# A change to a kernel

A Trainium2 kernel in raw Bass. Each change is traced through the code before it is run; then its result is given, and at the end why.

## The inputs

From the reference program:

~~~python
D_MODEL = 1024
BATCH = 1
SEQ = 512
DEPTH = 1
DEC_BATCH = 1
DEC_SEQ = 2048
PAST_LEN = 128
GRID_W = 64
GLA_HEADS = 4
GLA_DK = 64
GLA_DV = 128
GLA_LOWRANK = 16
GLA_TAU = 16.0
GLA_CHUNK = 64
NA_HEADS = 8
NA_DH = 64
NA_WIN_R = 8
NA_WIN_C = 16
NA_QBLOCK_C = 16
NA_BAND_C = 32
MIX_W = GLA_HEADS * GLA_DV + NA_HEADS * NA_DH
D_FF = 2816
CONV_W = 3
LN_EPS = 1e-5
RMS_EPS = 1e-6
DEEPNORM_ALPHA = (2.0 * DEPTH) ** 0.25
DEEPNORM_BETA = (8.0 * DEPTH) ** -0.25
IN_SIZES = (GLA_HEADS * GLA_DK, GLA_HEADS * GLA_DK, GLA_HEADS * GLA_DV, GLA_HEADS * GLA_DV,
            2 * GLA_LOWRANK, NA_HEADS * NA_DH, NA_HEADS * NA_DH, NA_HEADS * NA_DH)
IN_W = sum(IN_SIZES)
kernel_name = 'hymba_gla_natten_deepnorm_encoder'
_drawn_inputs = setup_inputs
def setup_inputs(seed: int = 0) -> dict:
    key = jax.random.key(seed)
    ks = jax.random.split(key, 24)
    nrm = lambda k, shape, scale: jax.random.normal(k, shape, jnp.float32) * scale
    gain = lambda k, shape: 1.0 + 0.02 * jax.random.normal(k, shape, jnp.float32)
    return {
        'x_prompt': nrm(ks[0], (BATCH, SEQ, D_MODEL), 1.0),
        'x_sample': nrm(ks[1], (DEC_BATCH, DEC_SEQ, D_MODEL), 1.0),
        'ln_in_g': gain(ks[2], (D_MODEL,)),
        'ln_in_b': nrm(ks[3], (D_MODEL,), 0.02),
        'w_in': nrm(ks[4], (DEPTH, D_MODEL, IN_W), D_MODEL ** -0.5),
        'gla_gate_w_fwd': nrm(ks[5], (DEPTH, GLA_LOWRANK, GLA_HEADS * GLA_DK), GLA_LOWRANK ** -0.5),
        'gla_gate_b_fwd': nrm(ks[6], (DEPTH, GLA_HEADS * GLA_DK), 0.1),
        'gla_gate_w_bwd': nrm(ks[7], (DEPTH, GLA_LOWRANK, GLA_HEADS * GLA_DK), GLA_LOWRANK ** -0.5),
        'gla_gate_b_bwd': nrm(ks[8], (DEPTH, GLA_HEADS * GLA_DK), 0.1),
        'gla_norm_g': gain(ks[9], (DEPTH, GLA_DV)),
        'na_rpb': nrm(ks[10], (DEPTH, NA_HEADS, 2 * NA_WIN_R - 1, 2 * NA_WIN_C - 1), 0.1),
        'w_out': nrm(ks[11], (DEPTH, MIX_W, D_MODEL), DEEPNORM_BETA * MIX_W ** -0.5),
        'ln1_g': gain(ks[12], (DEPTH, D_MODEL)),
        'ln1_b': nrm(ks[13], (DEPTH, D_MODEL), 0.02),
        'w_up': nrm(ks[14], (DEPTH, D_MODEL, 2 * D_FF), D_MODEL ** -0.5),
        'conv_w': nrm(ks[15], (DEPTH, CONV_W, 2 * D_FF), CONV_W ** -0.5),
        'conv_b': nrm(ks[16], (DEPTH, 2 * D_FF), 0.02),
        'w_down': nrm(ks[17], (DEPTH, D_FF, D_MODEL), DEEPNORM_BETA * D_FF ** -0.5),
        'ln2_g': gain(ks[18], (DEPTH, D_MODEL)),
        'ln2_b': nrm(ks[19], (DEPTH, D_MODEL), 0.02),
    }
def setup_inputs(seed=0):
    import zlib
    import numpy as np
    out = dict(_drawn_inputs(seed))
    spreads = {}
    factors = {'gla_gate_w_fwd': 3.559,
     'gla_gate_b_fwd': 8.0,
     'gla_gate_w_bwd': 3.74,
     'gla_gate_b_bwd': 8.0,
     'gla_norm_g': 8.0,
     'na_rpb': 8.0,
     'ln1_g': 2.77,
     'conv_b': 6.759,
     'ln2_g': 8.43,
     'ln2_b': 8.253,
     'ln1_b': 6.307}
    for name, (base, spread) in spreads.items():
        noise = np.random.default_rng([zlib.crc32(name.encode()), seed]).standard_normal(out[name].shape)
        drawn = base * np.exp(spread * noise) if base else spread * noise
        out[name] = __import__('jax').numpy.asarray(drawn.astype(out[name].dtype))
    for name, factor in factors.items():
        out[name] = (out[name] * factor).astype(out[name].dtype)
    return out
~~~

## The kernel

This version passes the check below. Parts that the changes do not touch are left out, as marked.

~~~python
from contextlib import ExitStack
import concourse.bass as bass
from concourse import mybir
import numpy as np
ALU = mybir.AluOpType
ACT = mybir.ActivationFunctionType
F32 = mybir.dt.float32
F32R = mybir.dt.float32r
I32 = mybir.dt.int32
AX_X = mybir.AxisListType.X
P = 128
D = 1024
KC = D // P
T_PROMPT, T_SAMPLE = 512, 2048
TOK = T_PROMPT + T_SAMPLE
BLK = 512
NBLK = TOK // BLK
TPB = BLK // P
NT = TOK // P
GLA_H, DK, DV, LOWRANK, TAU, CHUNK = 4, 64, 128, 16, 16.0, 64
NCHUNK = TOK // CHUNK
NA_H, DH = 8, 64
GRID_W, WIN_R, WIN_C, QB_C, BAND = 64, 8, 16, 16, 32
D_FF = 2816
FC = D_FF // P
LN_EPS, RMS_EPS = 1e-5, 1e-6
ALPHA = 2.0 ** 0.25
MASKED = -1e30
START = 1
UNITS = 4
# ... lines 31 to 39 left out
def three_pass(pe, out, lhs, rhs, first, last, skip=False):
# ... lines 41 to 45 left out
    def __init__(self, nc, ctx, stage, cleared=False):
        self.nc, self.ctx, self.stage, self.cleared = nc, ctx, stage, cleared
        self.sems = []
    def sb(self, name, shape, dt=F32):
        return self.ctx.enter_context(self.nc.sbuf_tensor(f"{self.stage}_{name}", shape, dt))
    def ps(self, name, shape, dt=F32):
        return self.ctx.enter_context(self.nc.psum_tensor(f"{self.stage}_{name}", shape, dt))
    def sem(self, name):
        if self.cleared:
            return self.nc.alloc_semaphore(name=f"{self.stage}_{name}")
        self.sems.append(self.ctx.enter_context(self.nc.semaphore(f"{self.stage}_{name}")))
        return self.sems[-1]
# ... lines 58 to 70 left out
VG_W = 2 * P
XRING, WRING, RAWS, TILES = 6, 10, 3, 8
TURN_AHEAD, LOAD_AHEAD = 3, 5
GT = TPB
SEQS = ((0, T_PROMPT // CHUNK), (T_PROMPT // CHUNK, NCHUNK))
CPB = BLK // CHUNK
IN_AT = {0: [45, 53, 61, 69, 77], 1: [49, 57, 65, 73, 81], 2: [109, 113, 117, 121, 125], 3: [129, 133, 137, 141, 145]}
OUT_AT = {0: [96, 99, 102, 105, 108], 1: [112, 116, 120, 124, 128], 2: [144, 148, 152, 155, 158],
          3: [160, 163, 166, 169, 172]}
TAIL = 4
def project_gla(nc, x, ln_g, ln_b, w_pass, w_lr, w_gate, b_gate, norm_g, ident_in, causal_in,
                rpb_pad, xln, xt_s, qk_s, lr_s, kq_s, tok_v, tok_g, tok_nv, rpb_rep, mix_hi, mix_lo):
    ins = sorted(((h, b) for h in range(GLA_H) for b in range(NBLK)), key=lambda hb: IN_AT[hb[0]][hb[1]])
# ... lines 84 to 116 left out
    with nc.cleanup_on_exit(), ExitStack() as ctx:
        st = Store(nc, ctx, "front", cleared=True)
# ... lines 119 to 129 left out
        stats, agg = st.sb("stats", [P, TILES, 2, 6]), st.sb("agg", [P, TILES, 2])
        std, rstd = (st.sb(n, [P, TILES]) for n in ("std", "rstd"))
        eps, rms_eps = st.sb("eps", [P, 1]), st.sb("rms_eps", [P, 1])
# ... lines 133 to 152 left out
        acc = st.ps("acc", [P, UNITS, BLK])
        bank = st.ps("bank", [P, 4, BLK])
        ps_z, ps_k, ps_u = bank[:, 0, :], bank[:, 1, :], bank[:, 2:4, :]
        ps_f, ps_b, ps_o, ps_w = (bank[:, i, :] for i in range(4))
        consts_in, gains_in, consts_set = st.sem("consts_in"), st.sem("gains_in"), st.sem("consts_set")
# ... lines 158 to 402 left out
            def root(T):
                act.wait_ge(measured, 2 * (T + 1))
                act.activation(std[:, T % TILES:T % TILES + 1], agg[:, T % TILES, 1:2], ACT.Sqrt,
                               bias=eps[:, 0:1]).then_inc(rooted, 1)
            def split(m):
                act.wait_ge(w_in[m % RAWS], 16 * (m // RAWS + 1))
                w_place_free(act, m)
                act.activation(w[:, m % WRING, 0, :], raw[:, m % RAWS, :], ACT.Copy).then_inc(w_hi, 1)
# ... lines 411 to 419 left out
            def evict(n, u):
                blk = n // KC
                if u < UNITS - 1:
                    act.wait_ge(acc_done, blk * (UNITS - 1) + u + 1)
                else:
                    act.wait_ge(stepped, n + 1)
                need(act, out_stored[u], 16 * stored_by(blk))
                if blk in VG_BLOCKS:
                    act.activation(out[:, u, VG_W:], acc[:, u, VG_W:], ACT.Silu).then_inc(gated, 1)
                else:
                    act.activation(out[:, u, :], acc[:, u, :], ACT.Copy).then_inc(copied[u], 1)
# ... lines 431 to 533 left out
        def _(dve):
            def measure(T):
                s = T % TILES
                dve.wait_ge(x_in[s], 16 * (T // TILES + 1))
                for half in range(2):
                    ins_ = dve.bn_stats(stats[:, s, half, :], region[:, s, half * BLK:(half + 1) * BLK])
                ins_.then_inc(measured, 1)
                dve.wait_ge(measured, 2 * T + 1)
                dve.bn_aggr(agg[:, s, :], stats[:, s].rearrange("p h s -> p (h s)")).then_inc(measured, 1)
# ... lines 543 to 552 left out
            def split(m):
                dve.wait_ge(w_hi, m + 1)
                dve.tensor_tensor(w[:, m % WRING, 1, :], raw[:, m % RAWS, :], w[:, m % WRING, 0, :].bitcast(F32),
                                  ALU.subtract).then_inc(w_lo, 1)
# ... lines 557 to 564 left out
            def evict(n, u):
                blk = n // KC
                if blk in VG_BLOCKS:
                    dve.wait_ge(gated, VG_BLOCKS.index(blk) * UNITS + u + 1)
                else:
                    dve.wait_ge(acc_done, blk * (UNITS - 1) + u + 1)
                need(dve, out_stored[u], 16 * stored_by(blk))
                width = VG_W if blk in VG_BLOCKS else BLK
                dve.tensor_copy(out[:, u, 0:width], acc[:, u, 0:width]).then_inc(copied[u], 1)
# ... lines 574 to 656 left out
            for n in range(-1, STEPS):
# ... lines 658 to 668 left out
                if p == 0:
                    if n + TURN_AHEAD < PER_PASS:
                        slice_lo(n + TURN_AHEAD)
                    if b + 1 < NBLK and kc < TPB:
                        T = (b + 1) * TPB + kc
# ... lines 674 to 838 left out
ROWS_U = BLK // GRID_W
# ... lines 840 to 842 left out
BIAS_ROWS, BIAS_COLS = 16, 48
# ... lines 844 to 848 left out
TABLE_ROWS = 48
# ... lines 850 to 852 left out
PARTS = ((8, 4, 12, 4), (20, 0, 16, 12), (36, 0, 12, 16), (0, 4, 8, 20))
# ... lines 854 to 857 left out
N_WRING, N_XRING, N_AHEAD, N_S = 12, 8, 6, 4
# ... lines 859 to 870 left out
def natten(nc, xt_s, w_pair, tok_v, rpb_rep, col_mask, row_mask, ident_in, mix_hi, mix_lo):
# ... lines 872 to 878 left out
    with nc.cleanup_on_exit(), ExitStack() as ctx:
        st = Store(nc, ctx, "near", cleared=True)
        ident = st.sb("ident", [P, P])
        cmask, rmask = st.sb("cmask", [P, 3, BAND]), st.sb("rmask", [P, TABLE_ROWS])
        bias = st.sb("bias", [P, 2, BIAS_ROWS, BIAS_COLS])
        table = st.sb("table", [P, 2, 3, TABLE_ROWS, BAND])
# ... lines 885 to 895 left out
        acc = st.ps("acc", [P, 3, BLK])
# ... lines 897 to 899 left out
        consts_in, bias_in = st.sem("consts_in"), st.sem("bias_in")
# ... lines 901 to 1018 left out
            def split(m):
                act.wait_ge(w_in[m % RAWS], 16 * (m // RAWS + 1))
                w_place_free(act, m)
                act.activation(w[:, m % N_WRING, 0, 0:P], raw[:, m % RAWS, 0:P], ACT.Copy, scale=DH ** -0.5)
                act.activation(w[:, m % N_WRING, 0, P:], raw[:, m % RAWS, P:], ACT.Copy).then_inc(w_hi, 1)
            def evict(n):
                B, b = n // KC, where(n)[1]
                act.wait_ge(acc_done, B + 1)
                act.activation(q[:, 0, b, :].rearrange("p (b a c) -> p a b c", b=NQB, c=QB_C),
                               acc[:, (2 * B) % 3, :].rearrange("p (a b c) -> p a b c", b=NQB, c=QB_C), ACT.Copy).then_inc(qk_hi, 1)
                act.wait_ge(stepped, n + 1)
                act.activation(k[:, 0, b * BLK:(b + 1) * BLK], acc[:, (2 * B + 1) % 3, :], ACT.Copy).then_inc(qk_hi, 1)
# ... lines 1031 to 1061 left out
            def split(m):
                dve.wait_ge(w_hi, m + 1)
                hi = w[:, m % N_WRING, 0, :].bitcast(F32)
                dve.scalar_tensor_tensor(w[:, m % N_WRING, 1, 0:P], raw[:, m % RAWS, 0:P], DH ** -0.5, hi[:, 0:P],
                                         ALU.mult, ALU.subtract)
                dve.tensor_tensor(w[:, m % N_WRING, 1, P:], raw[:, m % RAWS, P:], hi[:, P:], ALU.subtract).then_inc(w_lo, 1)
            def evict(n):
                B, b = n // KC, where(n)[1]
                dve.wait_ge(qk_hi, 2 * B + 1)
                order = "p (b a c) -> p a b c"
                dve.tensor_tensor(q[:, 1, b, :].rearrange(order, b=NQB, c=QB_C),
                                  acc[:, (2 * B) % 3, :].rearrange("p (a b c) -> p a b c", b=NQB, c=QB_C),
                                  q[:, 0, b, :].bitcast(F32).rearrange(order, b=NQB, c=QB_C), ALU.subtract).then_inc(qk_lo, 1)
                dve.wait_ge(qk_hi, 2 * B + 2)
                dve.tensor_tensor(k[:, 1, b * BLK:(b + 1) * BLK], acc[:, (2 * B + 1) % 3, :],
                                  k[:, 0, b * BLK:(b + 1) * BLK].bitcast(F32), ALU.subtract).then_inc(qk_lo, 1)
# ... lines 1078 to 1125 left out
        def _(pe):
# ... lines 1127 to 1155 left out
            def turn(j):
                groups = UNITS_NA[jobs[j][1]][1]
                if j == 0:
                    pe.wait_ge(consts_in, 48)
                for side in range(2):
                    pe.wait_ge(p_done, 2 * j + side + 1)
                    need(pe, pt_dve if side else pt_act, j)
                    for g in range(groups):
                        mm = pe.transpose(ps_t[:, side, g * P:(g + 1) * P], s[:, j % N_S, side, g * P:(g + 1) * P], ident[:])
                    mm.then_inc(t_done, 1)
            def weigh_values(j):
# ... lines 1167 to 1177 left out
                for g in range(groups):
                    for side in range(2):
                        mm = pe.matmul(ps_o[half_of(side), cb * P:(cb + 1) * P], v[:, first + g, cb, half_of(side)],
# ... lines 1181 to 1191 left out
HALF = D // 2
EDGE = 2
NBANK = 4
NW = 4
NRAW = 2
NGK = KC
GK_AHEAD = 6
UNITS_UP = 2 * FC
# ... lines 1200 to 1205 stand in the diff
    for b in range(NBLK):
        table += [(UP, b, u) for u in range(UNITS_UP)]
        if b + 1 < NBLK:
            table += [(MIX, b + 1, j) for j in range(SLOTS_MIX)]
        table += [(DOWN, b, j) for j in range(SLOTS_DOWN)]
    return table
def trunk(nc, xln, mix_hi, mix_lo, w_out, w_up, w_down, wo_s, wu_s, wd_s, conv, ln1_g, ln1_b, ln2_g, ln2_b, ident_in,
          x1, y_all):
    table = slot_table()
    place = {key: n for n, key in enumerate(table)}
    fresh = [b == 0 for _, b, _ in table]
# ... lines 1217 to 1227 left out
    with ExitStack() as ctx:
        st = Store(nc, ctx, "trunk")
# ... lines 1230 to 1237 left out
        gain1, shift1 = st.sb("gain1", [P, D]), st.sb("shift1", [P, D])
        gain2, shift2 = st.sb("gain2", [P, D]), st.sb("shift2", [P, D])
        cw = st.sb("cw", [P, FC, 2, 4])
        ident = st.sb("ident", [P, P])
# ... lines 1242 to 1250 stand in the diff
        acc = raw[:].rearrange("p a (b n) -> p a b n", b=2)
        y_last = g[0:1, 0:2, :].rearrange("p a n -> p (a n)")
        ps_h = st.ps("ps_h", [P, NBANK, BLK])
        ps_f = st.ps("ps_f", [P, TPB, HALF])
        consts_in, consts_set = st.sem("consts_in"), st.sem("consts_set")
        raw_in = [st.sem(f"raw_in_{i}") for i in range(NRAW)]
        w_in = [st.sem(f"w_in_{i}") for i in range(NW)]
        w_stored = [st.sem(f"w_stored_{i}") for i in range(NW)]
        m_in = [st.sem(f"m_in_{kc}") for kc in range(KC)]
        w_used = st.sem("w_used")
        split_hi, split_lo = st.sem("split_hi"), st.sem("split_lo")
        h_out = st.sem("h_out")
        edge_set, edge_saved, conv_step = st.sem("edge_set"), st.sem("edge_saved"), st.sem("conv_step")
        silu_done, g_done = st.sem("silu_done"), st.sem("g_done")
        gk_hi, gk_lo, gk_used = st.sem("gk_hi"), st.sem("gk_lo"), st.sem("gk_used")
        f_done, added = st.sem("f_done"), st.sem("added")
# ... lines 1267 to 1273 stand in the diff
        last_step, last_silu, acc_step = st.sem("last_step"), st.sem("last_silu"), st.sem("acc_step")
# ... lines 1275 to 1281 stand in the diff
        def evicted(b, stage):
# ... lines 1283 to 1290 stand in the diff
            at = T_PROMPT - 1 + (b - 1) * BLK + t * P
            skip = int(b == 1 and t == 0)
            return slice(at + skip, at + P), skip
        def tok(b, t):
            return slice(b * BLK + t * P, b * BLK + (t + 1) * P)
        def ring_free(eng, n):
            if n >= NW:
# ... lines 1298 to 1303 stand in the diff
            if b == LAST and stage == DOWN and j >= NW:
                eng.wait_ge(acc_step, 4 * (j - NW + 1))
            if b == 1:
                first = place[stage, 0, j]
                eng.wait_ge(w_stored[first % NW], 16 * (store_no[first] + 1))
            src = (wo_s, wu_s, wd_s)[stage][j]
            eng.dma_start(w[:, n % NW].bitcast(F32), src).then_inc(w_in[n % NW], 16)
# ... lines 1311 to 1330 left out
        def _(sp):
# ... lines 1332 to 1344 left out
            for n, (stage, b, j) in enumerate(table):
                if fresh[n]:
# ... lines 1347 to 1349 left out
                    src = (w_out, w_up, w_down)[stage][j]
                    sp.dma_start(raw[:, fi % NRAW], src).then_inc(raw_in[fi % NRAW], 16)
# ... lines 1352 to 1355 left out
                    if n == 5:
                        sp.dma_start(gain1[:], ln1_g.partition_broadcast(P)).then_inc(consts_in, 16)
# ... lines 1358 to 1365 stand in the diff
                    if n % 2 == 0:
                        load_split(sp, n)
                if stage == UP and b < LAST and 10 <= j < 10 + KC:
                    load_m(b + 1, j - 10)
        @block.gpsimd
        def _(pool):
            def load_rows(b, stage, t):
# ... lines 1373 to 1379 left out
                else:
                    rows, skip = out_rows(b, t)
# ... lines 1382 to 1391 left out
            def store_x1(b, t):
                pool.wait_ge(ln1_step, (b * TPB + t + 1) * 3)
                pool.dma_start(x1[tok(b, t), :], y[:, t, :]).then_inc(x1_stored[t], 16)
            def finish(b, t):
                k = b * TPB + t
                pool.wait_ge(centred, k + 1)
                pool.tensor_tensor(y[:, t, :], y[:, t, :], gain2[:], ALU.mult).then_inc(gained, 1)
                pool.wait_ge(gained, 2 * k + 1)
                pool.tensor_tensor(y[:, t, :], y[:, t, :], shift2[:], ALU.add).then_inc(gained, 1)
# ... lines 1401 to 1411 stand in the diff
                        finish(b - 1, t)
                if b < LAST:
                    for t in range(TPB):
                        load_rows(b + 1, MIX, t)
                    for t in range(TPB):
                        store_x1(b + 1, t)
                for t in range(TPB):
# ... lines 1419 to 1431 stand in the diff
        @block.scalar
        def _(act):
            def split(n):
                fi = fresh_no[n]
                act.wait_ge(raw_in[fi % NRAW], 16 * (fi // NRAW + 1))
# ... lines 1437 to 1444 stand in the diff
            def turn_out(b, t):
# ... lines 1446 to 1452 stand in the diff
                i, at = c % 2, 1 if b == 0 else EDGE
                act.wait_ge(w_used, place[UP, b, u] + 1)
                need(act, g_done, b * FC + c - 1)
# ... lines 1456 to 1459 left out
                act.activation(tt[:, i, s, :], ps_h[:, u % NBANK, :], ACT.Identity, bias=tap[:, 3:4],
                               scale=tap[:, at:at + 1]).then_inc(h_out, 1)
# ... lines 1462 to 1464 left out
            def split_g(b, r):
                k = r % FC
                act.wait_ge(g_done, b * FC + k + 1)
                gk_free(act, b, r)
                act.activation(m[:, 0, r % NGK, :], g[:, k, :], ACT.Copy).then_inc(gk_hi, 1)
            act.wait_ge(consts_set, 5)
            split(0)
            split(1)
            for n, (stage, b, j) in enumerate(table):
                ahead(n)
# ... lines 1475 to 1486 stand in the diff
                of, steps = gk_steps(stage, b, j)
                for r in steps:
                    split_g(of, r)
                if stage == DOWN:
                    if j == 0:
                        if b < LAST:
                            root(b + 1, MIX)
                        else:
                            act.wait_ge(last_step, 4)
# ... lines 1496 to 1511 stand in the diff
                fi = fresh_no[n]
                dve.wait_ge(split_hi, fi + 1)
# ... lines 1514 to 1537 stand in the diff
                    ins = measure(b, stage, 1, t)
                ins.then_inc(stats_done, 1)
                dve.wait_ge(stats_done, k + 1)
                for t in range(TPB):
                    ins = dve.bn_aggr(agg[:, t, :], stats[:, t].rearrange("p h s -> p (h s)"))
                ins.then_inc(var_done, 1)
# ... lines 1544 to 1547 left out
            def inverse(b, stage):
                k = norms(b, stage)
                dve.wait_ge(std_done, k + 1)
                dve.reciprocal(rstd[:], std[:]).then_inc(rstd_done, 1)
            def centre(b, stage, t, sem):
                dve.wait_ge(rstd_done, norms(b, stage) + 1)
                dve.tensor_scalar(y[:, t, :], y[:, t, :], agg[:, t, 0:1], rstd[:, t:t + 1],
                                  ALU.subtract, ALU.mult).then_inc(sem, 1)
# ... lines 1556 to 1563 stand in the diff
                dve.tensor_tensor(y[:, t, :], y[:, t, :], shift1[:], ALU.add).then_inc(ln1_step, 1)
            def turn_out(b, t):
                for half in range(2):
# ... lines 1567 to 1573 stand in the diff
                if b:
                    e = ((b - 1) * FC + c) * 2 + s
                    need(dve, edge_saved, e + 1 - 2 * FC if b > 1 else 0)
                    need(dve, conv_step, (b * UNITS_UP + 2 * c + s - 4) * 2 + 2)
                    dve.tensor_copy(hb[:, c % 2, s, 0:EDGE], carry[:, c, s, :]).then_inc(edge_set, 1)
            def product(b, c):
                i = c % 2
                dve.wait_ge(silu_done, b * FC + c + 1)
                dve.wait_ge(conv_step, (b * UNITS_UP + 2 * c + 2) * 2)
# ... lines 1583 to 1627 left out
            def last_rows(j):
                n = place[DOWN, LAST, j]
                half, pair = divmod(j, SLOTS_DOWN // 2)
                dve.wait_ge(w_in[n % NW], 16 * load_no[n])
                for i in range(2):
                    for hl in range(2):
# ... lines 1634 to 1636 left out
                        dve.scalar_tensor_tensor(a, w[:, n % NW, hl, i * HALF:(i + 1) * HALF].bitcast(F32),
                                                 last_g[:, 2 * pair + i:2 * pair + i + 1], a,
                                                 ALU.mult, ALU.add).then_inc(acc_step, 1)
            dve.memset(eps[:], LN_EPS).then_inc(consts_set, 1)
            dve.memset(ones[:], 1.0).then_inc(consts_set, 1)
            dve.memset(carry[:], 0.0).then_inc(consts_set, 1)
            dve.memset(hb[:, :, :, 0:1], 0.0).then_inc(consts_set, 1)
            dve.memset(hb[:, :, :, BLK + 1:BLK + 2], 0.0).then_inc(consts_set, 1)
            dve.wait_ge(consts_set, 5)
            split(0)
# ... lines 1647 to 1659 stand in the diff
                        statistics(b - 1, DOWN)
                    if b and 4 <= j < 4 + TPB:
                        if j == 4:
                            inverse(b - 1, DOWN)
                        centre(b - 1, DOWN, j - 4, centred)
                    up(b, j)
                    if j == UNITS_UP - 1:
                        product(b, FC - 1)
# ... lines 1668 to 1681 stand in the diff
                    if b < LAST:
                        if j == 0:
                            inverse(b + 1, MIX)
# ... lines 1685 to 1690 left out
                            last_product()
                        last_rows(j)
                    if j == SLOTS_DOWN // 2 - 1:
# ... lines 1694 to 1731 stand in the diff
                if fresh[n]:
                    pe.wait_ge(split_lo, fresh_no[n] + 1)
# ... lines 1734 to 1748 stand in the diff
                if u == 0:
                    pe.wait_ge(xt_lo, (b + 1) * TPB * 2)
                if u >= NBANK:
                    pe.wait_ge(h_out, b * UNITS_UP + u - NBANK + 1)
                for kc in range(KC):
                    cols = slice(kc * P, (kc + 1) * P)
                    mm = three_pass(pe, ps_h[:, u % NBANK, :], (w[:, n % NW, 0, cols], w[:, n % NW, 1, cols]),
# ... lines 1756 to 1759 left out
            def add_to(n, t, i, lhs, first, last, ps=ps_f):
                cols, out = slice(t * P, (t + 1) * P), slice(i * HALF, (i + 1) * HALF)
                return three_pass(pe, ps[:, t, :], (lhs[0][:, cols], lhs[1][:, cols]),
                                  (w[:, n % NW, 0, out], w[:, n % NW, 1, out]), first, last)
            def mix(n, b, j):
                half, pair = divmod(j, SLOTS_MIX // 2)
# ... lines 1766 to 1769 left out
                for t, i in ([(t, i) for t in range(TPB) for i in range(2)] if closing else
# ... lines 1771 to 1774 left out
                    mm = add_to(n, t, i, (m[:, 0, k], m[:, 1, k]), k == 0, k == KC - 1, ps_h if half and b == 0 else ps_f)
# ... lines 1776 to 1778 left out
            def down(n, b, j):
                half, pair = divmod(j, SLOTS_DOWN // 2)
                closing = pair == SLOTS_DOWN // 2 - 1
                for t, i in ([(t, i) for t in range(TPB) for i in range(2)] if closing else
# ... lines 1783 to 1785 left out
                    if t == 0:
                        pe.wait_ge(gk_lo, b * 2 * FC + r + 1)
                    if k == 0:
                        bank_free(b, DOWN, half, t)
                    mm = add_to(n, t, i, (m[:, 0, r % NGK], m[:, 1, r % NGK]), k == 0, k == FC - 1)
                    if i == 0 and t == TPB - 1:
                        mm.then_inc(gk_used, 1)
# ... lines 1793 to 1818 stand in the diff
    xln, x1 = scratch("xln", TOK, D), scratch("x1", TOK, D)
    xt_s, qk_s = scratch("xt_s", NBLK, KC, P, 2, BLK), scratch("qk_s", GLA_H, P, TOK)
    lr_s, kq_s = scratch("lr_s", 4 * LOWRANK, TOK), scratch("kq_s", GLA_H, NBLK, P, 2, BLK)
    tok_v, tok_g, tok_nv = (scratch(n, TOK, UNITS * P) for n in ("tok_v", "tok_g", "tok_nv"))
# ... lines 1823 to 1836 left out
    cut = np.cumsum([GLA_H * DK, GLA_H * DK, GLA_H * DV, GLA_H * DV, 2 * LOWRANK, NA_H * DH, NA_H * DH])
    gq, gk, gv, gg, glr, nq, nk, nv = np.split(w, cut, axis=1)
    by_head = np.stack([gq.reshape(D, GLA_H, DK), gk.reshape(D, GLA_H, DK)], axis=2).reshape(D, UNITS * P)
    half = GLA_H * DV // 2
# ... lines 1841 to 1877 left out
    y_all = nc.dram_tensor("y_all", (TOK, D), F32, kind="ExternalOutput").ap()
# ... lines 1879 to 1882 left out
~~~

## The check

Each version is built for the chip and then run in the instruction-level simulator with its race detector on. The run must end, and the outputs must be finite and agree with the reference within bounds. A version can fail by a data race, a semaphore race, a deadlock, NaN or inf, wrong values, a read of memory that it has not written, or a refusal by the build. The simulator fills memory that was never written with NaN and refuses most reads of bytes that still belong to an earlier tile.

## Change 1, to the kernel above

~~~diff
--- before.py
+++ after.py
@@ -1200,6 +1200,7 @@
 SLOTS_MIX = 2 * KC // 2
 SLOTS_DOWN = FC
 MIX, UP, DOWN = range(3)
+MIX_GROUP, DOWN_GROUP = NW, 3
 S0_TOK = T_PROMPT
 def slot_table():
     table = [(MIX, 0, half * (SLOTS_MIX // 2) + pair) for pair in range(SLOTS_MIX // 2) for half in range(2)]
@@ -1242,9 +1243,8 @@
         carry = st.sb("carry", [P, FC, 2, EDGE])
         stats, agg = st.sb("stats", [P, TPB, 2, 6]), st.sb("agg", [P, TPB, 2])
         std, rstd, eps = st.sb("std", [P, TPB]), st.sb("rstd", [P, TPB]), st.sb("eps", [P, 1])
-        offset = st.sb("offset", [P, TPB])
         stats_last, agg_last = st.sb("stats_last", [1, 2, 6]), st.sb("agg_last", [1, 2])
-        std_last, rstd_last, offset_last = (st.sb(f"{n}_last", [1, 1]) for n in ("std", "rstd", "offset"))
+        std_last, rstd_last = (st.sb(f"{n}_last", [1, 1]) for n in ("std", "rstd"))
         last_t = st.sb("last_t", [P, 2, 2, FC])
         last_g = st.sb("last_g", [P, FC])
         ones = st.sb("ones", [P, 1])
@@ -1267,7 +1267,9 @@
         y_in = [st.sem(f"y_in_{t}") for t in range(TPB)]
         stats_done, var_done, std_done, rstd_done = (st.sem(n) for n in ("stats_done", "var_done", "std_done", "rstd_done"))
         ln1_step, centred, gained = st.sem("ln1_step"), st.sem("centred"), st.sem("gained")
-        centre_set, end_gained = st.sem("centre_set"), st.sem("end_gained")
+        tile_done, tile_stats, tile_var = st.sem("tile_done"), st.sem("tile_stats"), st.sem("tile_var")
+        tile_std, tile_rstd, end_gained = st.sem("tile_std"), st.sem("tile_rstd"), st.sem("end_gained")
+        late_in = st.sem("late_in")
         x1_stored = [st.sem(f"x1_stored_{t}") for t in range(TPB)]
         y_stored = [st.sem(f"y_stored_{t}") for t in range(TPB)]
         tr_done, xt_hi, xt_lo = st.sem("tr_done"), st.sem("xt_hi"), st.sem("xt_lo")
@@ -1275,7 +1277,10 @@
         last_sum, last_in, last_out = st.sem("last_sum"), st.sem("last_in"), st.sem("last_out")
         block = ctx.enter_context(nc.Block())
         LAST = NBLK - 1
+        MIX_CLOSES, DOWN_CLOSES = SLOTS_MIX - MIX_GROUP, SLOTS_DOWN - DOWN_GROUP
         EVICTS = 2 * TPB
+        END_ORDER = (0, 1, TPB, 2, 3)
+        MIX_LAST = SLOTS_MIX - 1
         def need(eng, sem, value):
             if value > 0:
                 eng.wait_ge(sem, value)
@@ -1283,8 +1288,10 @@
             if stage == MIX:
                 return EVICTS * (2 * b - 1 if b else 0)
             return EVICTS * (2 * b + (2 if b < LAST else 1))
+        def rows_in(b, stage):
+            return evicted(b, stage) // EVICTS
         def norms(b, stage):
-            return evicted(b, stage) // EVICTS
+            return rows_in(b, stage) - 1
         def out_rows(b, t):
             if b == 0:
                 return slice(t * P, (t + 1) * P), 0
@@ -1298,6 +1305,10 @@
                 eng.wait_ge(w_used, n - NW + 1)
                 if fresh[n - NW]:
                     eng.wait_ge(w_stored[n % NW], 16 * (store_no[n - NW] + 1))
+        def turn_bank(b, t, half):
+            if b == 0:
+                return (ps_f, ps_h)[half][:, t, :]
+            return ps_h[:, 2 * (t % 2) + half, :]
         def load_split(eng, n):
             stage, b, j = table[n]
             ring_free(eng, n)
@@ -1358,8 +1369,9 @@
                         sp.dma_start(shift1[:], ln1_b.partition_broadcast(P)).then_inc(consts_in, 16)
                         sp.dma_start(ident[:], ident_in).then_inc(consts_in, 16)
                         sp.dma_start(cw[:], conv).then_inc(consts_in, 16)
-                        sp.dma_start(gain2[:], ln2_g.partition_broadcast(P)).then_inc(consts_in, 16)
-                        sp.dma_start(shift2[:], ln2_b.partition_broadcast(P)).then_inc(consts_in, 16)
+                    if n == SLOTS_MIX + 4:
+                        sp.dma_start(gain2[:], ln2_g.partition_broadcast(P)).then_inc(late_in, 16)
+                        sp.dma_start(shift2[:], ln2_b.partition_broadcast(P)).then_inc(late_in, 16)
                 else:
                     while unstored:
                         store_fresh(unstored.pop(0))
@@ -1401,11 +1413,12 @@
                 pool.wait_ge(gained, 2 * k + 2)
                 rows, skip = out_rows(b, t)
                 pool.dma_start(y_all[rows, :], y[skip:P, t, :]).then_inc(y_stored[t], 16)
+            pool.wait_ge(w_used, 1)
             for t in range(TPB):
                 load_rows(0, MIX, t)
-            pool.wait_ge(consts_in, 96)
             for t in range(TPB):
                 store_x1(0, t)
+            pool.wait_ge(late_in, 32)
             for b in range(NBLK):
                 if b:
                     for t in range(TPB):
@@ -1419,13 +1432,12 @@
                     load_rows(b, DOWN, t)
             pool.wait_ge(gk_lo, LAST * 2 * FC + FC + 2)
             pool.dma_start(y_last, x1[TOK - 1:TOK, :]).then_inc(last_in, 16)
-            finish(LAST, 0)
-            for i, t in enumerate(range(1, TPB)):
-                rows, skip = out_rows(LAST, t)
-                pool.wait_ge(end_gained, 2 * (i + 1))
-                pool.dma_start(y_all[rows, :], y[:, t, :]).then_inc(y_stored[t], 16)
-            pool.wait_ge(end_gained, 2 * TPB)
-            pool.dma_start(y_all[TOK - 1:TOK, :], y_last).then_inc(last_out, 16)
+            for i in END_ORDER:
+                pool.wait_ge(end_gained, 2 * (END_ORDER.index(i) + 1))
+                if i < TPB:
+                    pool.dma_start(y_all[out_rows(LAST, i)[0], :], y[:, i, :]).then_inc(y_stored[i], 16)
+                else:
+                    pool.dma_start(y_all[TOK - 1:TOK, :], y_last).then_inc(last_out, 16)
             for t in range(TPB):
                 pool.wait_ge(y_stored[t], 16 * NBLK)
             pool.wait_ge(last_out, 16)
@@ -1437,8 +1449,11 @@
                 ring_free(act, n)
                 act.activation(w[:, n % NW, 0], raw[:, fi % NRAW], ACT.Copy).then_inc(split_hi, 1)
             def ahead(n):
-                if n + 2 < len(table) and fresh[n + 2]:
+                if n + 2 < len(table) and fresh[n + 2] and n not in (MIX_LAST - 1, MIX_LAST):
                     split(n + 2)
+            def tile_root(i, std_of, agg_of, eps_of):
+                act.wait_ge(tile_var, i + 1)
+                act.activation(std_of, agg_of[:, 1:2], ACT.Sqrt, bias=eps_of).then_inc(tile_std, 1)
             def root(b, stage):
                 act.wait_ge(var_done, norms(b, stage) + 1)
                 act.activation(std[:], agg[:, :, 1], ACT.Sqrt, bias=eps[:, 0:1]).then_inc(std_done, 1)
@@ -1446,7 +1461,7 @@
                 for half in range(2):
                     act.wait_ge(tr_done, (b * TPB + t) * 2 + half + 1)
                     act.activation(xt[:, 0, half * 4:half * 4 + 4, t * P:(t + 1) * P],
-                                   ps_h[:, 2 * (t % 2) + half, :].rearrange("p (c n) -> p c n", n=P),
+                                   turn_bank(b, t, half).rearrange("p (c n) -> p c n", n=P),
                                    ACT.Copy).then_inc(xt_hi, 1)
             def up(b, u):
                 c, s = divmod(u, 2)
@@ -1475,12 +1490,19 @@
                 load = n + NW - 1
                 if load < len(table) and load % 2 and not fresh[load]:
                     load_split(act, load)
+                if n == MIX_LAST:
+                    for t in range(TPB):
+                        tile_root(t, std[:, t:t + 1], agg[:, t, :], eps[:, 0:1])
+                        if t == 2:
+                            turn_out(0, 0)
+                    turn_out(0, 1)
+                    split(MIX_LAST + 1)
+                    turn_out(0, 2)
+                    turn_out(0, 3)
+                    split(MIX_LAST + 2)
                 if stage == UP:
                     if b == 0 and j == 0:
-                        root(0, MIX)
-                        for t in range(TPB):
-                            turn_out(0, t)
-                        act.wait_ge(consts_in, 96)
+                        act.wait_ge(consts_in, 64)
                     if b and j == 3:
                         root(b - 1, DOWN)
                     up(b, j)
@@ -1496,16 +1518,11 @@
                             act.activation(last_t[:, 1, 0, :], last_t[:, 0, 0, :], ACT.Silu).then_inc(last_silu, 1)
                     if b < LAST and 2 <= j < 2 + TPB:
                         turn_out(b + 1, j - 2)
-            for t in range(TPB):
-                act.wait_ge(var_done, 2 * NBLK - 1 + t + 1)
-                act.activation(std[:, t:t + 1], agg[:, t, 1:2], ACT.Sqrt, bias=eps[:, 0:1]).then_inc(std_done, 1)
-                act.wait_ge(centre_set, t + 1)
-                act.activation(y[:, t, :], y[:, t, :], ACT.Identity, bias=offset[:, t:t + 1],
-                               scale=rstd[:, t:t + 1]).then_inc(centred, 1)
-            act.wait_ge(var_done, 2 * NBLK - 1 + TPB + 1)
-            act.activation(std_last[:], agg_last[:, 1:2], ACT.Sqrt, bias=eps[0:1, 0:1]).then_inc(std_done, 1)
-            act.wait_ge(centre_set, TPB + 1)
-            act.activation(y_last, y_last, ACT.Identity, bias=offset_last[:], scale=rstd_last[:]).then_inc(centred, 1)
+            for i in END_ORDER:
+                if i < TPB:
+                    tile_root(TPB + END_ORDER.index(i), std[:, i:i + 1], agg[:, i, :], eps[:, 0:1])
+                else:
+                    tile_root(TPB + END_ORDER.index(i), std_last[:], agg_last[:], eps[0:1, 0:1])
         @block.vector
         def _(dve):
             def split(n):
@@ -1514,24 +1531,51 @@
                 dve.tensor_tensor(w[:, n % NW, 1], raw[:, fi % NRAW], w[:, n % NW, 0].bitcast(F32),
                                   ALU.subtract).then_inc(split_lo, 1)
             def ahead(n):
-                if n + 2 < len(table) and fresh[n + 2]:
+                if n + 2 < len(table) and fresh[n + 2] and n not in (MIX_LAST - 1, MIX_LAST):
                     split(n + 2)
             def evict(b, stage, half, tiles=range(TPB)):
                 e = evicted(b, stage) + half * TPB
                 for t in tiles:
                     if half == 0:
-                        dve.wait_ge(y_in[t], 16 * (norms(b, stage) + 1))
+                        dve.wait_ge(y_in[t], 16 * (rows_in(b, stage) + 1))
                     if t < TPB - 1:
-                        dve.wait_ge(f_done, e // TPB * (TPB - 1) + t + 1)
+                        dve.wait_ge(f_done, (e // TPB - 2) * (TPB - 1) + t + 1)
                     else:
                         last = SLOTS_MIX if stage == MIX else SLOTS_DOWN
                         dve.wait_ge(w_used, place[stage, b, (half + 1) * last // 2 - 1] + 1)
-                    part = y[:, t, half * HALF:(half + 1) * HALF]
-                    src = ps_h if (b, stage, half) == (0, MIX, 1) else ps_f
-                    dve.scalar_tensor_tensor(part, part, ALPHA, src[:, t, :], ALU.mult, ALU.add).then_inc(added, 1)
+                    add_rows(t, half, ps_f)
+            def add_rows(t, half, src):
+                part = y[:, t, half * HALF:(half + 1) * HALF]
+                dve.scalar_tensor_tensor(part, part, ALPHA, src[:, t, :], ALU.mult, ALU.add).then_inc(added, 1)
             def measure(b, stage, half, t):
                 dve.wait_ge(added, evicted(b, stage) + half * TPB + t + 1)
                 return dve.bn_stats(stats[:, t, half, :], y[:, t, half * HALF:(half + 1) * HALF])
+            def tile_norm(i, rows, stats_of, agg_of, std_of, rstd_of, gain_of, shift_of, done, base):
+                dve.wait_ge(tile_stats, i + 1)
+                dve.bn_aggr(agg_of, stats_of).then_inc(tile_var, 1)
+                dve.wait_ge(tile_var, i + 1)
+                dve.scalar_tensor_tensor(rows, rows, agg_of[:, 0:1], gain_of, ALU.subtract, ALU.mult).then_inc(done, 1)
+                dve.wait_ge(tile_std, i + 1)
+                dve.reciprocal(rstd_of, std_of).then_inc(tile_rstd, 1)
+                dve.wait_ge(tile_rstd, i + 1)
+                dve.wait_ge(done, base + 1)
+                return dve.scalar_tensor_tensor(rows, rows, rstd_of, shift_of, ALU.mult, ALU.add)
+            def first_norm(t):
+                dve.wait_ge(y_in[t], 16)
+                if t < TPB - 1:
+                    dve.wait_ge(tile_done, t + 1)
+                else:
+                    dve.wait_ge(w_used, SLOTS_MIX)
+                for half, src in enumerate((ps_f, ps_h)):
+                    add_rows(t, half, src)
+                for half in range(2):
+                    dve.wait_ge(added, 2 * t + half + 1)
+                    ins = dve.bn_stats(stats[:, t, half, :], y[:, t, half * HALF:(half + 1) * HALF])
+                ins.then_inc(tile_stats, 1)
+                if t == 0:
+                    dve.wait_ge(consts_in, 64)
+                tile_norm(t, y[:, t, :], stats[:, t].rearrange("p h s -> p (h s)"), agg[:, t, :], std[:, t:t + 1],
+                          rstd[:, t:t + 1], gain1[:], shift1[:], ln1_step, 3 * t).then_inc(ln1_step, 2)
             def statistics(b, stage):
                 k = norms(b, stage)
                 for t in range(TPB):
@@ -1556,8 +1600,6 @@
             def norm1(b, t):
                 centre(b, MIX, t, ln1_step)
                 k = (b * TPB + t) * 3
-                if b == 0 and t == 0:
-                    dve.wait_ge(consts_in, 96)
                 dve.wait_ge(ln1_step, k + 1)
                 dve.tensor_tensor(y[:, t, :], y[:, t, :], gain1[:], ALU.mult).then_inc(ln1_step, 1)
                 dve.wait_ge(ln1_step, k + 2)
@@ -1567,7 +1609,7 @@
                     dve.wait_ge(xt_hi, (b * TPB + t) * 2 + half + 1)
                     at = (slice(None), slice(half * 4, half * 4 + 4), slice(t * P, (t + 1) * P))
                     dve.tensor_tensor(xt[:, 1, half * 4:half * 4 + 4, t * P:(t + 1) * P],
-                                      ps_h[:, 2 * (t % 2) + half, :].rearrange("p (c n) -> p c n", n=P),
+                                      turn_bank(b, t, half).rearrange("p (c n) -> p c n", n=P),
                                       xt[:, 0, half * 4:half * 4 + 4, t * P:(t + 1) * P].bitcast(F32),
                                       ALU.subtract).then_inc(xt_lo, 1)
             def edge_in(b, c, s):
@@ -1647,13 +1689,17 @@
             split(1)
             for n, (stage, b, j) in enumerate(table):
                 ahead(n)
+                if n == MIX_LAST:
+                    for t in range(TPB):
+                        first_norm(t)
+                        if t == 2:
+                            turn_out(0, 0)
+                    turn_out(0, 1)
+                    split(MIX_LAST + 1)
+                    turn_out(0, 2)
+                    turn_out(0, 3)
+                    split(MIX_LAST + 2)
                 if stage == UP:
-                    if b == 0 and j == 0:
-                        for t in range(TPB):
-                            norm1(0, t)
-                            if t:
-                                turn_out(0, t - 1)
-                        turn_out(0, TPB - 1)
                     if j == 0:
                         edge_in(b, 0, 0)
                     if b and j == 1:
@@ -1668,14 +1714,12 @@
                 of, steps = gk_steps(stage, b, j)
                 for r in steps:
                     split_g(of, r)
-                if stage == MIX:
+                if stage == MIX and b:
                     if j == SLOTS_MIX // 2 - 1:
                         first_half(b, MIX)
                     if j == SLOTS_MIX - 1:
                         evict(b, MIX, 1)
                         statistics(b, MIX)
-                        if b == 0:
-                            inverse(0, MIX)
                 if stage == DOWN:
                     if j == 0 and b == LAST:
                         last_token()
@@ -1694,38 +1738,31 @@
                         first_half(b, DOWN)
                     if j == SLOTS_DOWN - 1 and b < LAST:
                         evict(b, DOWN, 1)
-            end = 2 * NBLK - 1
-            def end_norm(i, agg_of, std_of, rstd_of, offset_of, stats_of):
-                dve.wait_ge(stats_done, end + i + 1)
-                dve.bn_aggr(agg_of, stats_of).then_inc(var_done, 1)
-                dve.wait_ge(std_done, end + i + 1)
-                dve.reciprocal(rstd_of, std_of).then_inc(rstd_done, 1)
-                dve.wait_ge(rstd_done, end + i + 1)
-                dve.tensor_scalar(offset_of, agg_of[:, 0:1], rstd_of, -1.0, ALU.mult, ALU.mult).then_inc(centre_set, 1)
-            for t in range(TPB):
-                evict(LAST, DOWN, 1, [t])
-                measure(LAST, DOWN, 1, t).then_inc(stats_done, 1)
-                end_norm(t, agg[:, t, :], std[:, t:t + 1], rstd[:, t:t + 1], offset[:, t:t + 1],
-                         stats[:, t].rearrange("p h s -> p (h s)"))
-            dve.wait_ge(last_in, 16)
-            dve.wait_ge(last_sum, 1)
-            for half in range(2):
-                part = y_last[:, half * HALF:(half + 1) * HALF]
-                dve.scalar_tensor_tensor(part, part, ALPHA, ps_h[0:1, half, :], ALU.mult, ALU.add).then_inc(added, 1)
-            dve.wait_ge(added, 2 * NBLK * EVICTS + 2)
-            for half in range(2):
-                ins = dve.bn_stats(stats_last[:, half, :], y_last[:, half * HALF:(half + 1) * HALF])
-            ins.then_inc(stats_done, 1)
-            end_norm(TPB, agg_last[:], std_last[:], rstd_last[:], offset_last[:],
-                     stats_last[:].rearrange("p h s -> p (h s)"))
-            def end_gain(i, rows, gain_of, shift_of, order):
-                dve.wait_ge(centred, order)
-                dve.tensor_tensor(rows, rows, gain_of, ALU.mult).then_inc(end_gained, 1)
-                dve.wait_ge(end_gained, 2 * i + 1)
-                dve.tensor_tensor(rows, rows, shift_of, ALU.add).then_inc(end_gained, 1)
-            for i, t in enumerate(range(1, TPB)):
-                end_gain(i, y[:, t, :], gain2[:], shift2[:], LAST * TPB + t + 1)
-            end_gain(TPB - 1, y_last, gain2[0:1, :], shift2[0:1, :], NBLK * TPB + 1)
+            base = evicted(LAST, DOWN) + TPB
+            dve.wait_ge(late_in, 32)
+            for k, i in enumerate(END_ORDER):
+                if i < TPB:
+                    if i < TPB - 1:
+                        dve.wait_ge(tile_done, TPB - 1 + i + 1)
+                    else:
+                        dve.wait_ge(w_used, len(table))
+                    add_rows(i, 1, ps_f)
+                    dve.wait_ge(added, base + sum(2 if o == TPB else 1 for o in END_ORDER[:k]) + 1)
+                    dve.bn_stats(stats[:, i, 1, :], y[:, i, HALF:]).then_inc(tile_stats, 1)
+                    tile_norm(TPB + k, y[:, i, :], stats[:, i].rearrange("p h s -> p (h s)"), agg[:, i, :], std[:, i:i + 1],
+                              rstd[:, i:i + 1], gain2[:], shift2[:], end_gained, 2 * k).then_inc(end_gained, 1)
+                    continue
+                dve.wait_ge(last_in, 16)
+                dve.wait_ge(last_sum, 1)
+                for half in range(2):
+                    part = y_last[:, half * HALF:(half + 1) * HALF]
+                    dve.scalar_tensor_tensor(part, part, ALPHA, ps_h[0:1, half, :], ALU.mult, ALU.add).then_inc(added, 1)
+                dve.wait_ge(added, base + k + 2)
+                for half in range(2):
+                    ins = dve.bn_stats(stats_last[:, half, :], y_last[:, half * HALF:(half + 1) * HALF])
+                ins.then_inc(tile_stats, 1)
+                tile_norm(TPB + k, y_last, stats_last[:].rearrange("p h s -> p (h s)"), agg_last[:], std_last[:], rstd_last[:],
+                          gain2[0:1, :], shift2[0:1, :], end_gained, 2 * k).then_inc(end_gained, 1)
         @block.tensor
         def _(pe):
             def ready(n):
@@ -1734,15 +1771,19 @@
                 else:
                     pe.wait_ge(w_in[n % NW], 16 * load_no[n])
             def turn(b, t):
+                if (b, t) == (0, 0):
+                    pe.wait_ge(consts_in, 64)
                 pe.wait_ge(ln1_step, (b * TPB + t + 1) * 3)
                 for half in range(2):
-                    if t >= 2:
+                    if b == 0:
+                        pe.wait_ge(added, 2 * (t + 1))
+                    elif t >= 2:
                         pe.wait_ge(xt_lo, (b * TPB + t - 2) * 2 + half + 1)
                     else:
                         need(pe, h_out, b * UNITS_UP)
                     for q in range(4):
                         kc = half * 4 + q
-                        mm = pe.transpose(ps_h[:, 2 * (t % 2) + half, q * P:(q + 1) * P],
+                        mm = pe.transpose(turn_bank(b, t, half)[:, q * P:(q + 1) * P],
                                           y[:, t, kc * P:(kc + 1) * P], ident[:])
                     mm.then_inc(tr_done, 1)
             def up(n, b, u):
@@ -1793,26 +1834,69 @@
                     if closing and i == 1 and t < TPB - 1:
                         mm.then_inc(f_done, 1)
                 mm.then_inc(w_used, 1)
+            def mix_group():
+                for t in range(TPB):
+                    if t == TPB - 1:
+                        turn(0, 0)
+                    for n in range(MIX_CLOSES, SLOTS_MIX):
+                        half, pair = divmod(table[n][2], SLOTS_MIX // 2)
+                        if t == 0:
+                            ready(n)
+                        for i in range(2):
+                            k = 2 * pair + i
+                            if t == 0 and half == 0:
+                                pe.wait_ge(m_in[k], 32)
+                            mm = add_to(n, t, i, (m[:, 0, k], m[:, 1, k]), False, k == KC - 1, ps_h if half else ps_f)
+                        if t == TPB - 1:
+                            mm.then_inc(w_used, 1)
+                    if t < TPB - 1:
+                        mm.then_inc(tile_done, 1)
+            def down_group(n0):
+                for t in range(TPB):
+                    for n in range(n0, len(table)):
+                        pair = table[n][2] - SLOTS_DOWN // 2
+                        if t == 0:
+                            ready(n)
+                        for i in range(2):
+                            k = 2 * pair + i
+                            r = FC + k
+                            if t == 0:
+                                pe.wait_ge(gk_lo, LAST * 2 * FC + r + 1)
+                            mm = add_to(n, t, i, (m[:, 0, r % NGK], m[:, 1, r % NGK]), False, k == FC - 1)
+                        if t == TPB - 1:
+                            mm.then_inc(w_used, 1)
+                    if t < TPB - 1:
+                        mm.then_inc(tile_done, 1)
+                    if t == 1:
+                        last_sums()
+            def last_sums():
+                pe.wait_ge(acc_step, 4 * FC)
+                pe.wait_ge(h_out, NBLK * UNITS_UP)
+                for half in range(2):
+                    pe.matmul(ps_h[0:1, half, :], ones[:], acc[:, 0, half, :], start=True, stop=False)
+                    mm = pe.matmul(ps_h[0:1, half, :], ones[:], acc[:, 1, half, :], start=False, stop=True)
+                mm.then_inc(last_sum, 1)
             for n, (stage, b, j) in enumerate(table):
+                if stage == MIX and b == 0 and n >= MIX_CLOSES:
+                    if n == MIX_CLOSES:
+                        mix_group()
+                    continue
+                if stage == DOWN and b == LAST and j >= DOWN_CLOSES:
+                    if j == DOWN_CLOSES:
+                        down_group(n)
+                    continue
                 ready(n)
                 if stage == MIX:
                     mix(n, b, j)
                 elif stage == UP:
                     if b == 0 and j == 0:
-                        pe.wait_ge(consts_in, 96)
-                        for t in range(TPB):
+                        for t in range(1, TPB):
                             turn(0, t)
                     up(n, b, j)
                 else:
                     down(n, b, j)
                     if b < LAST and 2 <= j < 2 + TPB:
                         turn(b + 1, j - 2)
-            pe.wait_ge(acc_step, 4 * FC)
-            pe.wait_ge(h_out, NBLK * UNITS_UP)
-            for half in range(2):
-                pe.matmul(ps_h[0:1, half, :], ones[:], acc[:, 0, half, :], start=True, stop=False)
-                mm = pe.matmul(ps_h[0:1, half, :], ones[:], acc[:, 1, half, :], start=False, stop=True)
-            mm.then_inc(last_sum, 1)
 def encoder(nc, a, y_all):
     def scratch(name, *shape):
         return nc.dram_tensor(name, shape, F32).ap()
~~~

### Trace

1. Hunks, in order.
- 1200: constants `MIX_GROUP = NW` (4) and `DOWN_GROUP = 3`.
- 1242: SBUF `offset` and `offset_last` removed.
- 1267: `centre_set` replaced by `tile_done`, `tile_stats`, `tile_var`, `tile_std`, `tile_rstd`, `late_in`.
- 1275, 1283: `MIX_CLOSES`, `DOWN_CLOSES`, `END_ORDER`, `MIX_LAST`; `rows_in`, with `norms` now one lower.
- 1298: `turn_bank`, choosing PSUM banks of `ps_f` and `ps_h`.
- 1358: `gain2`/`shift2` loads move to n = 12 on `late_in`.
- 1401, 1419: pool start waits and the end stores.
- 1437 to 1496: scalar `ahead` exception, `tile_root`, a block at `MIX_LAST`, a new end.
- 1514 to 1694: vector `add_rows`, `tile_norm`, `first_norm`, the same block, a new end.
- 1734, 1793: tensor `turn`, `mix_group`, `down_group`, `last_sums`, and the main loop.

2. Table indices. `SLOTS_MIX = 2 * KC // 2` = 8. The first comprehension gives n = 0..7 with j = 0,4,1,5,2,6,3,7. So `MIX_CLOSES` = 4, `MIX_LAST` = 7, and n = 8 is (UP, 0, 0). `fresh = [b == 0 ...]` is true for n = 0..8. `NW` is 4, so n = 4..7 use ring slots 0..3.

3. Norm counts. `evicted` gives 0 for MIX 0, 8 for MIX 1, 16 for DOWN 0, 72 for DOWN 4. `rows_in` is 0, 1, 2 and 9. `norms` is 0 for MIX 1 and 1 for DOWN 0. MIX 0 no longer increments `stats_done`, `var_done`, `std_done` or `rstd_done`, since `if stage == MIX and b:` excludes it and the calls `root(0, MIX)` and `inverse(0, MIX)` are removed. `dve.wait_ge(stats_done, k + 1)` with k = 0 is met by MIX 1's own increment. In `evict`, MIX 1 half 0 has e = 8 and `(e // TPB - 2) * (TPB - 1)` = 0, which fits `f_done` no longer being raised by MIX 0's closing slots. These counts agree.

4. Constants. `consts_in` now receives four DMAs (`gain1`, `shift1`, `ident`, `cw`), total 64, and the changed waits ask 64. `late_in` receives two, total 32, asked in full by the pool and by the vector end. The Trainium skill's page on DMA says only the full count shows that the data has landed. The waits ask for the full totals, so nothing is read early here.

5. Ring progress through the first block. Do n = 4..7 get their weights? `split(0)` and `split(1)` precede the loop. `ahead(0)` to `ahead(5)` make `split(2)` to `split(7)`. `split(4)` to `split(7)` need `w_used` 1 to 4, through `ring_free`; slots 0..3 are run by `mix`, which raises it to 4. So `mix_group` passes its four `ready(n)` calls at t = 0, and no cycle exists up to there.

6. `mix_group` by hand. At t = 0, 1, 2 the eight matmuls of each tile run and `tile_done` reaches 1, 2, 3. At t = 3 `turn(0, 0)` comes first: it waits `consts_in` 64, `ln1_step` 3 and `added` 2. Can the vector engine supply these without t = 3? `first_norm(0)` waits only `y_in[0]`, `tile_done` 1, `consts_in` and the scalar `tile_root(0)`. It raises `added` to 2, then `ln1_step` by 1 and by 2, to 3. So `turn(0, 0)` runs into `ps_f[:, 0, :]` and `ps_h[:, 0, :]`, both already read, as `added` 2 shows. `tr_done` becomes 2. Tile 3's matmuls then raise `w_used` to 8, which frees `first_norm(3)`. This part closes.

7. Scalar engine at n = 7. It runs `tile_root(0)` to `tile_root(2)`, `turn_out(0, 0)` (waits `tr_done` 1 and 2, both met), `tile_root(3)`, then `turn_out(0, 1)`. That one waits `tr_done >= (0 * TPB + 1) * 2 + 0 + 1` = 3. Only `turn(0, 1)` can raise `tr_done` past 2.

8. Where is `turn(0, 1)` issued? In the tensor loop n = 4..7 take the `continue` branch. At n = 8 the order is `ready(n)`, and only then, under `elif stage == UP`, `for t in range(1, TPB): turn(0, t)`. `ready(8)` takes the fresh branch: `pe.wait_ge(split_lo, fresh_no[n] + 1)`. The definition of `fresh_no` is left out; since the first nine entries are all fresh and `split` increments `split_lo` once per fresh slot, the passing use of it makes this 9.

9. Who raises `split_lo` to 9? By step 5 it stands at 8 after `split(7)`. Does `ahead(6)` make `split(8)`, as before the change? No: `n not in (MIX_LAST - 1, MIX_LAST)` excludes n = 6 and n = 7 on both engines. `split(8)` is now `split(MIX_LAST + 1)`, which stands after `turn_out(0, 1)` in both programs. On the vector side `turn_out(0, 1)` waits `xt_hi` 3, raised by the scalar engine's `turn_out(0, 1)`, and vector `split(8)` also needs `split_hi` 9 from scalar `split(8)`.

10. The cycle: the tensor engine waits at `ready(8)` for `split_lo` 9. The vector engine waits in `turn_out(0, 1)` for `xt_hi` 3. The scalar engine waits in `turn_out(0, 1)` for `tr_done` 3. `tr_done` 3 needs `turn(0, 1)`, which stands behind `ready(8)` in the tensor program. Could a reorder rescue it? The Trainium skill's TensorE page allows only LDWEIGHTS to be pulled ahead of matmuls in flight; the transposes stand behind a wait in the instruction stream. No other printed line increments `tr_done` or `split_lo`. The cycle does not depend on timing.

11. Can something else be met earlier? `tile_norm` uses `scalar_tensor_tensor` on SBUF rows with `[P, 1]` scalars, and each read of `agg`, `std` and `rstd` follows a wait (`tile_var`, `tile_std`, `tile_rstd`). `then_inc(ln1_step, 2)` from a compute engine raises a question: the Trainium skill's overview lists increments of 1 for compute semaphores. No printed line shows whether the builder refuses 2, so it stays a possibility only. The three matmul destinations in use while vector reads run are other banks: when tile 0 is read, tensor writes go to tile 1's banks and later, each tile being one 2 KiB bank of `ps_f` or `ps_h`.

12. The end, briefly. `base` = 76. For `END_ORDER` 0, 1, 4, 2, 3 the `added` waits are 77, 78, 80, then 81 and 82, each the count after the item's own adds. `last_sums` runs at t = 1 and waits `acc_step` 88 (4 * 22), raised while the vector engine handles its last slots, before its end block. `end_gained` reaches 2(k + 1) per item, as the pool asks. None of this is reached.

13. Weighing. The certain fault is the three-engine cycle between `ready(8)`, `turn_out(0, 1)` and the moved `split(8)`, met on every schedule just after the first mix block. The increment of 2 is only a possible refusal. The forecast is a hang, with the tensor engine stopped at `split_lo` 9.

Verdict before the run: it deadlocks (chance of passing: 3 in 100).

### Result

The version deadlocked.

~~~text
DeadlockException: Deadlock detected!
simulate(): machine quiescent with 19 timeline(s) still parked — deadlock:
  core 0 I-15663: parked on SemWait { wait: SyncWait { sync_type: semaphore, id: 122, ant_name: Some("trunk_split_lo"), wait_mode: sem_ge_imm, wait_value: Some(9), wait_reg: None }, receive_overhead_ns: 0 }
  core 0 I-16291: parked on SemWait { wait: SyncWait { sync_type: semaphore, id: 151, ant_name: Some("trunk_late_in"), wait_mode: sem_ge_imm, wait_value: Some(32), wait_reg: None }, receive_overhead_ns: 8 }
  core 0 I-16591: parked on SemWait { wait: SyncWait { sync_type: semaphore, id: 160, ant_name: Some("trunk_tr_done"), wait_mode: sem_ge_imm, wait_value: Some(3), wait_reg: None }, receive_overhead_ns: 8 }
  core 0 I-19319: parked on SemWait { wait: SyncWait { sync_type: semaphore, id: 161, ant_name: Some("trunk_xt_hi"), wait_mode: sem_ge_imm, wait_value: Some(3), wait_reg: None }, receive_overhead_ns: 7 }
[cut]
~~~

## Trying a fix

Steps 8 to 10 found this fault: the message's `tr_done` 3 and `xt_hi` 3 are two of their three waits, and its `split_lo` 9 is the value of the third; `late_in` 32 is a bystander. `turn(0, 1)` must precede `ready(8)`; issuing it after `mix_group()` keeps the delayed splits.

~~~diff
--- before.py
+++ after.py
@@ -1881,4 +1881,6 @@
                     if n == MIX_CLOSES:
                         mix_group()
+                        for t in range(1, TPB):
+                            turn(0, t)
                     continue
                 if stage == DOWN and b == LAST and j >= DOWN_CLOSES:
@@ -1890,7 +1892,4 @@
                     mix(n, b, j)
                 elif stage == UP:
-                    if b == 0 and j == 0:
-                        for t in range(1, TPB):
-                            turn(0, t)
                     up(n, b, j)
                 else:
~~~

Tiles 1 to 3 now need only `ln1_step` 6, 9, 12 and `added` 4, 6, 8, all raised by `first_norm` before `split(8)`, so `tr_done` reaches 8 and the splits follow. `up` still waits for `xt_lo` 8 before it reuses the banks. The end section, never reached so far, and the left-out `bank_free` may hide a second fault; their printed counts agree, so a pass is likely. Chance of passing: 84 in 100.

The patched version passed the check.

The pass confirms that moving `turn(0, 1)` to `turn(0, 3)` before `ready(8)` cures the ring, in the simulator and not on a chip. It also runs the end section, where no second fault showed; the forecast's worry about the left-out `bank_free` was a guess. Nothing of the change is given up: the splits stay delayed, and `up` already stood behind these transposes. Neither hunk was tested alone.

## Why change 1 failed

Each engine runs its own waits in program order, as the code writes them, so a wait hangs when what would raise its semaphore stands behind another wait that only instructions after the first one can release, directly or through other engines. Before the change `ahead(6)` made `split(8)` on both engines ahead of every `turn_out`, so `ready(8)` could safely stand before the transposes. The cycle does not depend on timing, so a chip would hang too.

The trace in hindsight. The forecast was right, for the right cause; steps 7 to 10 decided it.

One statement is false. Step 6: "waits only `y_in[0]`, `tile_done` 1, `consts_in` and the scalar `tile_root(0)`"; `first_norm(0)` also waits for `added`, `tile_stats`, `tile_var`, `tile_rstd` and `ln1_step`, all raised by the vector engine itself, so the conclusion stands.

Two counts are also wrong, without effect on the forecast. Step 6's "eight matmuls of each tile" are eight `add_to` calls, each of them a `three_pass`. Step 11's "three matmul destinations" and "each tile being one 2 KiB bank of `ps_f` or `ps_h`" miscount: `ps_h if half else ps_f` gives each tile one bank in each of the two.

Step 8's value 9 rested on the left-out `fresh_no`; the message confirms it. Step 11's doubt over `then_inc(ln1_step, 2)` is settled for the check: the patched version keeps that line and passes. The end counts of step 12 recount correctly and stand unchanged in the patched version.

To carry over. When a change moves whatever raises a semaphore behind a wait for another engine, check that nothing which must release that wait, directly or through further engines, itself stands behind a wait for the moved increment.
